# A change to a kernel

A Trainium2 kernel in raw Bass. Each change is traced through the code before it is run; then its result is given, and at the end why.

## The inputs

From the reference program:

~~~python
D_MODEL = 1024
BATCH = 1
SEQ = 256
DEPTH = 2
DEC_BATCH = 1
DEC_SEQ = 32
PAST_LEN = 512
CHUNK = 64
HEAD_DIM = 64
A_HEADS = 4
IDX_HEADS = 8
IDX_DIM = 32
TOPK_MAX = 256
B_GROUPS = 4
B_CHUNK = 128
C_HEADS = 4
D_HEADS = 4
BRANCH_WIDTH = 4 * HEAD_DIM
N_BRANCH = 4
D_FF = 2816
CONV_W = 3
Q_BLOCK = 128
ROPE_THETA = 10000.0
EPS = 1e-6
F_BIAS_INIT = 2.0
IN_SIZES = (A_HEADS * HEAD_DIM, A_HEADS * HEAD_DIM, A_HEADS * HEAD_DIM,
            IDX_HEADS * IDX_DIM, IDX_DIM, IDX_HEADS,
            B_GROUPS * HEAD_DIM, B_GROUPS * HEAD_DIM,
            C_HEADS * HEAD_DIM, C_HEADS * HEAD_DIM, C_HEADS * HEAD_DIM, C_HEADS,
            D_HEADS * HEAD_DIM, D_HEADS * HEAD_DIM, D_HEADS * HEAD_DIM)
IN_COLS = sum(IN_SIZES)
kernel_name = 'hybrid_streaming_encoder_step'
~~~

The reference program's inputs, by name, type and shape:

~~~text
x_prompt: float32 [1, 256, 1024]
x_sample: float32 [1, 32, 1024]
cache_a_k: float32 [2, 1, 512, 4, 64]
cache_a_v: float32 [2, 1, 512, 4, 64]
cache_a_kidx: float32 [2, 1, 512, 32]
cache_c_k: float32 [2, 1, 512, 4, 64]
cache_c_v: float32 [2, 1, 512, 4, 64]
cache_c_logf: float32 [2, 1, 512, 4]
cache_d_k: float32 [2, 1, 512, 4, 64]
cache_d_v: float32 [2, 1, 512, 4, 64]
state_ffn_conv: float32 [2, 1, 2, 5632]
c_prompt: float32 [1, 1024]
c_sample: float32 [1, 1024]
norm1_g: float32 [2, 1024]
norm2_g: float32 [2, 1024]
w_mod: float32 [2, 1024, 6144]
b_mod: float32 [2, 6144]
w_in: float32 [2, 1024, 3116]
f_bias: float32 [2, 4]
lnv_g: float32 [2, 256]
lnv_b: float32 [2, 256]
w_spatial: float32 [2, 4, 128, 128]
b_spatial: float32 [2, 4, 128]
w_branch: float32 [2, 4, 256, 1024]
w_gate: float32 [2, 1024, 4096]
b_gate: float32 [2, 4096]
w_out: float32 [2, 1024, 1024]
w_up: float32 [2, 1024, 5632]
w_conv: float32 [2, 3, 5632]
b_conv: float32 [2, 5632]
w_down: float32 [2, 2816, 1024]
final_g: float32 [1024]
~~~

## The kernel

This version passes the check below. Parts that the changes do not touch are left out, as marked.

~~~python
from contextlib import ExitStack
import concourse.bass as bass
from concourse import mybir
F32 = mybir.dt.float32
F32R = mybir.dt.float32r
ALU = mybir.AluOpType
ACT = mybir.ActivationFunctionType
X = mybir.AxisListType.X
P = 128
DM = 1024
DEPTH = 2
TP, TS = 256, 32
T = TP + TS
# ... lines 14 to 19 left out
KT = DM // P
FT = FF // P
# ... lines 22 to 36 left out
PIECE = 1024
NMOD = 48
MOD_A = 16
MOD_A_PAIRS, MOD_PAIRS = MOD_A // 2, NMOD // 2
MOD_B_PAIRS = MOD_PAIRS - MOD_A_PAIRS
MOD_BLOCKS = NMOD // 4
Q_IN, Q_GATE, Q_BRANCH, Q_OUT, Q_UP = 0, 26, 58, 66, 74
# ... lines 44 to 46 left out
IN_CHUNKS = ((0, 1), (1, 3), (3, 5), (5, 7), (7, 8), (8, 8))
# ... lines 48 to 96 left out
NSPLIT = Q_DOWN + KT * 3
NPIECE = NMOD + NSPLIT
RING = 4
AHEAD = 3
NI, NU = 6, 4
C_ID, C_ONE = 0, P
C_EPS = 2 * P
C_QS = C_EPS + 8
# ... lines 105 to 112 left out
NCONST = C_HALF + 2
# ... lines 114 to 116 left out
V_CB = V_CONV + 3 * 2 * FT
# ... lines 118 to 123 left out
CC = T + 2
GAP = 2 + TP
UPB, SILB, PRODB = 0, 4, 6
def encoder(nc, x_fm, mod_first, mod_vecs, c_fm, stream, vecs, consts, final_g, keys_t, vals, kidx_t, logf_past, w_sp_t,
            y_fm, o_proj, o_ki, o_vb, o_logf, o_conv):
    with ExitStack() as ctx:
# ... lines 130 to 142 left out
        raw, _, _ = place("raw", [P, RING, PIECE], F32)
        whi, _, _ = place("whi", [P, RING, PIECE], F32R)
        wlo, _, _ = place("wlo", [P, RING, PIECE], F32R)
        cst, _, _ = place("cst", [P, NCONST], F32)
        vec, _, _ = place("vec", [P, NVEC], F32)
        x, _, _ = place("x", [P, KT, T], F32)
        work, work_at, _ = place("work", [P, KT, T], F32)
        hh, _, _ = place("hh", [P, KT, CC], F32R)
        hl, _, _ = place("hl", [P, KT, CC], F32R)
        oh, _, _ = place("oh", [P, KT, CC], F32R)
        ol, _, _ = place("ol", [P, KT, CC], F32R)
# ... lines 154 to 161 left out
        first, _, n = place("first", [P, MOD_A, PIECE], F32, at=proj_at)
# ... lines 163 to 200 left out
        mod, _, _ = place("mod", [P, NMOD, 2], F32)
        mvec, _, _ = place("mvec", [P, DEPTH * NMV], F32)
        norm_a, _, _ = place("norm_a", [P, 2, KT, 2], F32)
# ... lines 204 to 206 left out
        rstd, _, _ = place("rstd", [P, T], F32)
        shifts, _, _ = place("shifts", [P, NI, 2], F32)
        ctx.enter_context(nc.sbuf_tensor("fence", [P, top[0] - base + 64], mybir.dt.uint8))
        ps = ctx.enter_context(nc.psum_tensor("ps", [P, 8, 512], F32))
        flat = ps[:].rearrange("p b n -> p (b n)")
        def sem(name):
            return ctx.enter_context(nc.semaphore(name))
        per_layer = {}
        def signal(name, n):
            per_layer[name] = n
            return sem(name)
        raw_loaded = [sem(f"raw_loaded{s}") for s in range(RING)]
        bank_free = [sem(f"bank_free{b}") for b in range(2)]
        TILES2 = (DOWN_TILE + KT) // 2
        start_loaded = sem("start_loaded")
        consts_loaded = sem("consts_loaded")
        y_stored = sem("y_stored")
        vecs_loaded = signal("vecs_loaded", 3 * 16)
        kix_loaded = signal("kix_loaded", 16)
        kv_d_loaded = signal("kv_d_loaded", 2 * 16)
        kv_c_loaded = signal("kv_c_loaded", 2 * 16)
        kv_a_loaded = signal("kv_a_loaded", 2 * 16)
# ... lines 229 to 234 stand in the diff
        hi_ready = signal("hi_ready", NSPLIT)
        lo_ready = signal("lo_ready", NSPLIT)
        piece_done = signal("piece_done", NSPLIT + 24)
        rows_taken = signal("rows_taken", 2)
        rows_turned = signal("rows_turned", 2)
        mod_ready = signal("mod_ready", 2)
        squared = signal("squared", 2 * KT)
        squares_added = signal("squares_added", 2 * KT)
        sums_ready = signal("sums_ready", 2)
        rstd_guess = signal("rstd_guess", 2)
        x_scaled = signal("x_scaled", 2 * KT)
        h_scaled = signal("h_scaled", 2 * KT)
        hh_ready = signal("hh_ready", 2 * KT)
        hl_ready = signal("hl_ready", 2 * KT)
        uh_ready = signal("uh_ready", 2 * KT)
        ul_ready = signal("ul_ready", 2 * KT)
        in_scaled = signal("in_scaled", NI)
# ... lines 252 to 315 left out
        fah_ready = signal("fah_ready", FT)
        fal_ready = signal("fal_ready", FT)
        c_ready, c_exp, c_sig = sem("c_ready"), sem("c_exp"), sem("c_sig")
        y_ready = sem("y_ready")
        fin = [sem(f"final{i}") for i in range(6)]
# ... lines 321 to 327 stand in the diff
            return l * n + ((n if k is None else k) + start_at.get(signal.name, 0))
        def taken(l, tiles):
            return l * TILES2 + (tiles + 1)
        def slot_for(l, piece):
            return (l * NSPLIT + piece) % RING
        def loaded(l, piece, more=0):
            at = l * NSPLIT + piece
            return more + 16 * sum(len(parts_of(n % NSPLIT)) for n in range(at % RING, at + 1, RING))
        def mod_pairs(l):
            return MOD_PAIRS if l + 1 < DEPTH else MOD_B_PAIRS
        act_own, dve_own = sem("act_own"), sem("dve_own")
# ... lines 339 to 344 left out
        def split_at(n):
            return [q for q in range(AHEAD, Q_OUT + AHEAD) if max(done(q - RING), 0) == n]
# ... lines 347 to 354 left out
        @block.sync
        def _(sp):
            rounds = stream.rearrange("l (r s) p n -> l r s p n", s=2)
            sp.dma_start(cmod[:, :, 0:2], c_fm).then_inc(c_loaded, 16)
# ... lines 359 to 369 stand in the diff
                        sp.dma_start(raw[:, slot + j, :], rounds[l, pair, j]).then_inc(raw_loaded[slot + j], 16)
                def load_piece(q):
                    slot = slot_for(l, q)
                    if l or q >= RING:
                        sp.wait_ge(lo_ready, upto(l, lo_ready, q - RING + 1))
                    for tile, a, e, c in parts_of(q):
                        o = raw[:, slot, c * P:(c + e - a) * P]
                        if tile[0] == "branch":
                            w = stream[l, NMOD + NIN + 4 * KT + 2 * BRANCHES[tile[1]] + tile[2] // 4]
                            n = tile[2] % 4 * P
                            sp.dma_start(o.rearrange("p (k n) -> p k n", n=P),
                                         w.rearrange("p (k n) -> p k n", k=2)[:, a:e, n:n + P]).then_inc(raw_loaded[slot], 16)
# ... lines 382 to 388 stand in the diff
                    sp.dma_start(fg[:], final_g).then_inc(consts_loaded, 16)
                sp.wait_ge(bank_free[0], taken(l, 0))
                sp.wait_ge(bank_free[1], taken(l, 0))
                sp.wait_ge(mod_ready, upto(l, mod_ready, 0))
# ... lines 393 to 395 left out
                def split_rounds(a, b, at):
                    with sp.Fori(0, (b - a) // 2) as r:
                        for i in range(2):
                            sp.wait_ge(lo_ready, upto(l, lo_ready, r * 4 + 2 * (a + i) - 2))
                            load(r * 2 + at // 2 + a + i, slot_for(l, 2 * (a + i)))
                def load_mod(n):
                    sp.wait_ge(mod_read, upto(l, mod_read, n))
# ... lines 403 to 406 left out
                for q in range(RING, Q_OUT):
# ... lines 408 to 426 left out
                    if q == first_store:
                        sp.wait_ge(roped, upto(l, roped))
                        sp.wait_ge(f_ready, upto(l, f_ready))
                        sp.sem_inc(settled, 1)
# ... lines 431 to 441 left out
            for k in range(0, KT, 2):
                sp.wait_ge(y_ready, k // 2 + 1)
                sp.dma_start(y_fm[:, k:k + 2, :], work[:, k:k + 2, :]).then_inc(y_stored, 16)
# ... lines 445 to 448 left out
        def _(pool):
            for s in (*bank_free, lo_ready, piece_done, tail_stored):
                pool.sem_inc(s, 1)
            for l in range(DEPTH):
                def low(slot, q):
                    pool.wait_ge(hi_ready, upto(l, hi_ready, q + 1))
                    nc.gpsimd.tensor_tensor(wlo[:, slot, :], raw[:, slot, :], whi[:, slot, :].bitcast(F32),
                                                  ALU.subtract).then_inc(lo_ready, 1)
                def lows(a, b):
                    n = (b - a) // RING
                    if n:
                        with pool.Fori(0, n) as r:
                            for j in range(RING):
                                low(slot_for(l, a + j), r * RING + (a + j))
                    for q in range(a + n * RING, b):
                        low(slot_for(l, q), q)
                def norm_low(n, a=0, b=KT):
                    high, dst, src, w = (hh, hl, work, T) if n == 1 else (oh, ol, hup, CC)
                    for k in range(a, b):
                        pool.wait_ge(hh_ready, upto(l, hh_ready, (n - 1) * KT + k + 1))
                        nc.gpsimd.tensor_tensor(dst[:, k, 0:w], src[:, k, :], high[:, k, 0:w].bitcast(F32),
                                                ALU.subtract).then_inc(hl_ready, 1)
                def lows_and_norm(q, n, steps):
                    for pieces, a, b in steps:
                        lows(q, q + pieces)
                        q += pieces
                        norm_low(n, a, b)
# ... lines 476 to 485 stand in the diff
        @block.tensor
        def _(pe):
            mm = nc.tensor.matmul
            ident = cst[:, C_ID:C_ID + P]
# ... lines 490 to 492 left out
            def mod_quad(bank, j, half, pieces):
                for g in range(4):
                    at = 32 * (4 * half + g)
                    i = mm(ps[32 * g:32 * g + 32, bank, :], cpad[:, at + 30 - 2 * j:at + 62 - 2 * j],
                           pieces[g // 2][:, (g % 2) * 512:(g % 2 + 1) * 512], start=(j + half == 0), stop=True,
                           skip_group_check=True)
                i.then_inc(mod_read, 1)
            def mod_turn(bank, blocks, taken_rows):
                pe.wait_ge(rows_taken, taken_rows)
                for m in range(4):
                    i = mm(ps[:, bank, m * 32:m * 32 + 2 * blocks], mod_rows[:, m * P:(m + 1) * P],
                           sel[:, 0:2 * blocks], start=True, stop=True, skip_group_check=True)
                i.then_inc(rows_turned, 1)
            def sum_squares(l, n):
# ... lines 507 to 519 stand in the diff
                    m = n - MOD_B_PAIRS
                    if m == 0:
                        pe.wait_ge(mod_ready, upto(l, mod_ready, 1))
                    k = n if m < 0 else m
                    mod_quad(MOD_BANK, k // 2, k % 2, [mraw[:, i, :] for i in range(2)])
                def product(out, slot, wcols, terms, ready=None, before=0):
                    n = len(terms)
                    for i, (k, high, low) in enumerate(terms):
                        if ready is not None:
                            pe.wait_ge(ready, upto(l, ready, before + i + 1))
                        a, b = k * P * wcols[0] + wcols[1] * P, k * P * wcols[0] + wcols[1] * P + P
                        mm(out, whi[:, slot, a:b], high, start=(i == 0 and wcols[2]), stop=False)
                        mm(out, whi[:, slot, a:b], low, start=False, stop=False)
                        last = mm(out, wlo[:, slot, a:b], high, start=False, stop=(i == n - 1 and wcols[3]))
                    return last
                h_terms = [(k, hh[:, k, 0:T], hl[:, k, 0:T]) for k in range(KT)]
# ... lines 536 to 543 left out
                def mixer_tile(n, out, terms, ready=None):
                    for i, (high, low) in enumerate(terms):
                        q, c = divmod(CHUNK0[n] + i, KT)
                        if i == 0 or c == 0:
                            pe.wait_ge(lo_ready, upto(l, lo_ready, q + 1))
# ... lines 549 to 554 left out
                    last.then_inc(piece_done, 1)
                pe.wait_ge(mod_ready, upto(l, mod_ready, 0))
                pe.sem_inc(settled, 1)
                def swap(n):
# ... lines 559 to 561 left out
                    pe.wait_ge(bank_free[t % 2], taken(l, t // 2 + 1))
# ... lines 563 to 569 left out
                    mm(ps[:, SWAP_BANK[n], 0:T], cst[:, perm:perm + P], proj[:, t, :], start=True, stop=True).then_inc(swapped, 1)
# ... lines 571 to 684 left out
                def sample_logits(n, k_t):
# ... lines 686 to 690 left out
                    else:
                        pe.wait_ge(kv_a_loaded, upto(l, kv_a_loaded))
                        pe.sem_inc(settled, 1)
# ... lines 694 to 746 left out
                def attend(n, k, q_t, k_t, v_t):
                    if k == 0:
                        pe.wait_ge(probs_tok, upto(l, probs_tok, 4 * n))
                        pe.wait_ge(roped, upto(l, roped))
                        pe.sem_inc(settled, 1)
# ... lines 752 to 773 left out
                def branch_tile(q):
# ... lines 775 to 778 left out
                    if j < 0:
                        pe.wait_ge(bank_free[TURN0[q] % 2], taken(l, TURN0[q] // 2))
# ... lines 781 to 786 left out
                    mixer_tile(q, ps[:, branch_bank(q), 0:T],
                               [(oh[:, 2 * i + k, 0:T], ol[:, 2 * i + k, 0:T]) for k in range(2)])
                for q, tile in enumerate(TILES):
                    if tile[0] == "branch":
                        if late(tile) >= 0:
# ... lines 792 to 815 stand in the diff
                        i.then_inc(piece_done, 1)
# ... lines 817 to 823 stand in the diff
                        swap(n)
                    if t == 6:
                        pe.wait_ge(bank_free[MISC % 2], taken(l, MISC // 2 + 1))
                        for b, (a, n) in enumerate(((0, P), (P, P), (TP, TS))):
                            i = mm(ps[0:n, 7, 8 * b:8 * b + IH], proj[WROW:WROW + IH, MISC, a:a + n],
# ... lines 829 to 833 left out
                    if t == 8:
                        pe.wait_ge(w_read, upto(l, w_read))
                        mm(ps[:, 7, 32:32 + IH], cst[0:TS, C_REP:C_REP + P], small[0:TS, 32:40], start=True, stop=True).then_inc(w_spread, 1)
# ... lines 837 to 850 left out
                    if t == 19:
                        pe.wait_ge(scored, upto(l, scored))
                        pe.wait_ge(bank_free[0], taken(l, NIN // 2 - 5))
                        pe.wait_ge(bank_free[1], taken(l, NIN // 2 - 5))
                        pe.sem_inc(settled, 1)
# ... lines 856 to 897 left out
                for m in range(KT):
                    t = OUT_TILE + m
                    pe.wait_ge(lo_ready, upto(l, lo_ready, Q_OUT + m + 1))
                    pe.wait_ge(bank_free[t % 2], taken(l, t // 2))
                    product(ps[:, t % 2, 0:T], slot_for(l, Q_OUT + m), (1, 0, True, True), merged_terms,
                            merged_l if m == 0 else None).then_inc(piece_done, 1)
                def up_piece(slot, q, bank, convolved_tiles, ready=None):
                    pe.wait_ge(lo_ready, upto(l, lo_ready, q + 1))
                    if convolved_tiles is not None:
                        pe.wait_ge(convolved, upto(l, convolved, convolved_tiles))
                    product(ps[:, bank, 2:2 + CC], slot, (1, 0, True, True), up_terms, ready, KT).then_inc(piece_done, 1)
                for j in range(NU):
                    pe.wait_ge(lo_ready, upto(l, lo_ready, Q_UP + j + 1))
# ... lines 911 to 916 left out
                    i.then_inc(piece_done, 1)
                pe.wait_ge(pads_ready, upto(l, pads_ready, 2))
                def up_highs_first(slot, q, bank, convolved_tiles, ready=None):
                    o = ps[:, bank, 2:2 + CC]
                    pe.wait_ge(hi_ready, upto(l, hi_ready, q + 1))
# ... lines 922 to 928 left out
                    pe.wait_ge(lo_ready, upto(l, lo_ready, q + 1))
                    for k, high, low in up_terms:
                        i = mm(o, wlo[:, slot, k * P:(k + 1) * P], high, start=False, stop=(k == KT - 1))
                    i.then_inc(piece_done, 1)
# ... lines 933 to 938 left out
                pe.sem_inc(settled, 1)
                for m in range(KT):
                    k0 = 0
                    t = DOWN_TILE + m
                    pe.wait_ge(bank_free[t % 2], taken(l, t // 2))
                    for c in range(3):
                        n = 3 * m + c
                        pe.wait_ge(lo_ready, upto(l, lo_ready, Q_DOWN + n + 1))
# ... lines 947 to 949 left out
                        product(ps[:, t % 2, 0:CC], slot_for(l, Q_DOWN + n), (1, 0, c == 0, c == 2), terms).then_inc(piece_done, 1)
                        k0 += DOWN_SPLIT[c]
            pe.wait_ge(squares_added, upto(DEPTH, squares_added, -1))
            mm(ps[:, 7, 0:T], cst[:, C_ONE:C_ONE + P], work[:, 0, :], start=True, stop=False)
            pe.wait_ge(squared, upto(DEPTH, squared, 0))
            mm(ps[:, 7, 0:T], cst[:, C_ONE:C_ONE + P], work[:, KT - 1, :], start=False, stop=True).then_inc(sums_ready, 1)
        @block.scalar
        def _(act):
            A = nc.scalar.activation
            eps = cst[:, C_EPS:C_EPS + 1]
            def exp_and_log():
                nc.scalar.preload_act_table_set("natural_log_exp_and_others")
            exp_and_log()
            act.wait_ge(c_loaded, 16)
            A(cmod[:, :, 2:4], cmod[:, :, 0:2], ACT.Exp, scale=-1.0).then_inc(c_exp, 1)
            act.wait_ge(x_loaded, 16)
# ... lines 966 to 972 stand in the diff
                    ins.then_inc(act_own, 1)
                    act.wait_ge(act_own, count[0] + at)
                def high(q):
                    slot = slot_for(l, q)
                    act.wait_ge(raw_loaded[slot], loaded(l, q))
                    if l or q >= RING:
                        act.wait_ge(piece_done, upto(l, piece_done, done(q - RING)))
                    else:
                        act.wait_ge(piece_done, upto(l, piece_done, 0))
                    A(whi[:, slot, :], raw[:, slot, :], ACT.Copy).then_inc(hi_ready, 1)
                def high_in_loop(r, q, k, step):
                    slot = slot_for(l, q)
                    act.wait_ge(raw_loaded[slot], loaded(l, q, r * (16 * step // RING)))
                    act.wait_ge(piece_done, upto(l, piece_done, r * step + k))
                    A(whi[:, slot, :], raw[:, slot, :], ACT.Copy).then_inc(hi_ready, 1)
# ... lines 988 to 994 left out
                def square(m, tile):
                    act.wait_ge(bank_free[tile % 2], taken(l, tile // 2 + 1))
                    A(work[:, m, :] if m else ps[:, 7, 0:T], x[:, m, :], ACT.Square).then_inc(squared, 1)
                def u_high(n, m):
                    u = oh if n == 1 else hh
                    for g, (a, b, o) in enumerate(((0, TP, 0), (TP, T, TP + 2))):
                        i = A(u[:, m, o:o + b - a], x[:, m, a:b], ACT.Copy, scale=norm_a[:, n - 1, m, g:g + 1])
                    i.then_inc(uh_ready, 1)
                def root(n):
                    act.wait_ge(sums_ready, upto(l, sums_ready, n))
                    in_order(A(rstd[:], ps[:, 7, 0:T], ACT.Ln, scale=1.0 / DM, bias=eps))
                    A(rstd[:], rstd[:], ACT.Exp, scale=-0.5).then_inc(rstd_guess, 1)
                def norm_high(n, a, b):
                    h, src, w = (hh, work, T) if n == 1 else (oh, hup, CC)
                    for k in range(a, b):
# ... lines 1010 to 1034 stand in the diff
                def take_gate(q, b, m):
                    g, t = KT * b + m, TURN0[q]
                    act.wait_ge(piece_done, upto(l, piece_done, q + 1))
                    if g - GB >= KT:
                        act.wait_ge(weighted, upto(l, weighted, g - GB - KT + 1))
                    elif g >= GB:
                        n = TURN0[branch_no(g - GB)]
                        act.wait_ge(bank_free[n % 2], taken(l, n // 2 + 1))
                    v = V_GATE + KT * BRANCHES[b] + m
                    A(gb[:, g % GB, :], ps[:, t % 2, 0:T], ACT.Sigmoid if g in DIRECT else ACT.Identity,
                      bias=vec[:, v:v + 1]).then_inc(bank_free[t % 2], 1)
                def sigmoid(a, b):
                    for g in (b - 2, b - 1):
                        n = TURN0[gate_no(g)]
                        act.wait_ge(bank_free[n % 2], taken(l, n // 2 + 1))
# ... lines 1050 to 1053 left out
                def rows_out(sample_bank, taken_out):
                    A(vt[:, 0:2, :], ps[:, 4, :].rearrange("p (c n) -> p c n", c=2), ACT.Copy)
                    A(vt[0:TS, 2, :], ps[0:TS, sample_bank, 0:256], ACT.Copy).then_inc(taken_out, 1)
                def soft_log(out, in_, logged):
                    in_order(A(out, in_, ACT.Abs))
                    in_order(A(out, out, ACT.Exp, scale=-1.0))
                    A(out, out, ACT.Ln, bias=1.0).then_inc(logged, 1)
# ... lines 1061 to 1070 left out
                def z_weights(h):
# ... lines 1072 to 1074 left out
                    A(d_wt[:, h % 2, :], ps[:, 2 + h % 2, :], ACT.Exp).then_inc(wt_ready, 1)
                def take_out(j, t):
                    A(oh[:, t, 0:T], ps[:, 6 + j, 0:T], ACT.Copy).then_inc(oh_ready, 1)
# ... lines 1078 to 1123 left out
                    if k == 10:
                        act.wait_ge(pv_done, upto(l, pv_done, 4 * n + 4))
                        for j in range(2):
                            take_out(j, 4 * (1 - n) + j)
                def merged_high(m):
# ... lines 1129 to 1135 stand in the diff
                        if tile[1] == NB - 1 and tile[2] + 1 in LAST_GROUPS.values():
                            group = {e: a for a, e in LAST_GROUPS.items()}[tile[2] + 1]
                            for m in range(group, tile[2] + 1):
                                merged_high(m)
                        continue
# ... lines 1141 to 1146 left out
                    if t == 8:
                        act.wait_ge(bank_free[0], taken(l, (BV + 2) // 2))
                        act.wait_ge(bank_free[1], taken(l, (BV + 2) // 2))
# ... lines 1150 to 1154 left out
                    if t == 13:
                        act.wait_ge(var_ready, upto(l, var_ready))
                        in_order(A(rstd[:], ps[:, 7, 0:T], ACT.Ln, scale=1.0 / 256, bias=eps))
                        A(rstd[:], rstd[:], ACT.Exp, scale=-0.5).then_inc(b_guess, 1)
                    if t == 14:
# ... lines 1160 to 1163 left out
                        A(fx, fx, ACT.Ln, bias=1.0).then_inc(f_log, 1)
# ... lines 1165 to 1181 left out
                    if t == 24:
                        act.wait_ge(znew_logw, upto(l, znew_logw))
                        A(d_new[:, 1, :].rearrange("p (b n) -> p b n", b=2), znew, ACT.Exp).then_inc(wnew_ready, 1)
# ... lines 1185 to 1198 left out
                        attend(0, t - 32, CQ)
                    if 42 < t <= 52:
                        attend(1, t - 42, AQ)
                    if t in BULK:
                        sigmoid(*BULK[t])
# ... lines 1204 to 1210 stand in the diff
                high(Q_OUT + AHEAD)
                act.wait_ge(merged_l, upto(l, merged_l))
                u_shift(2)
                for m in range(KT):
                    square(m, OUT_TILE + m)
                    u_high(2, m)
                    high(Q_OUT + m + 1 + AHEAD)
                    if m == 3:
                        exp_and_log()
                root(2)
                nc.scalar.preload_act_table_set("silu_and_others")
                def shift_up(j):
                    act.wait_ge(up_scaled, upto(l, up_scaled, j + 1))
                    for g, (a, n) in enumerate(((2, TP), (4 + TP, TS))):
# ... lines 1225 to 1232 left out
                def up_tile(p, odd, g, r):
# ... lines 1234 to 1241 left out
                    bank = up_bank(u) if r is None and p == 0 else UPB + u
                    A(conv[:, u, :], ps[:, bank, 2:2 + CC], ACT.Identity, scale=vec[:, at(V_CONV + 2 * 2 * FT + g * FT)],
                      bias=vec[:, at(V_CB + g * FT)])
                    ends = ps[:, bank:bank + 1, TP:TP + 68].rearrange("p o (s c) -> p o s c", s=2)[:, :, :, 0:2]
                    A(tail[:, at(g * FT)], ends, ACT.Copy).then_inc(tap_ready, 1)
# ... lines 1247 to 1254 left out
                def product_high(p, odd):
                    act.wait_ge(product_ready, upto(l, product_ready, p + 1))
                    A(fah[:, bass.ds(p, 1), :] if not isinstance(p, int) else fah[:, p:p + 1, :],
                            ps[:, PRODB + odd:PRODB + odd + 1, 0:CC], ACT.Copy).then_inc(fah_ready, 1)
# ... lines 1259 to 1294 left out
            act.wait_ge(sums_ready, upto(DEPTH, sums_ready, 1))
            A(rstd[:], ps[:, 7, 0:T], ACT.Ln, scale=1.0 / DM, bias=eps).then_inc(fin[2], 1)
            act.wait_ge(fin[2], 1)
            A(rstd[:], rstd[:], ACT.Exp, scale=-0.5).then_inc(fin[3], 1)
        @block.vector
        def _(dve):
# ... lines 1301 to 1308 left out
            V.tensor_tensor(cpad[:].rearrange("p (k n) -> p k n", n=32)[:, 0:KT, 30:32], cs, cmod[:, :, 0:2], ALU.mult).then_inc(c_sig, 1)
# ... lines 1310 to 1314 left out
            def add_square(l, n, k):
                at = (n - 2) * KT + k + 1
                dve.wait_ge(squared, upto(l, squared, at))
                if k == 0:
                    dve.sem_inc(squares_added, 1)
# ... lines 1320 to 1324 left out
            def mod_take(bank, pairs_read):
                dve.wait_ge(mod_read, pairs_read)
                V.tensor_copy(mod_rows[:], ps[:, bank, :]).then_inc(rows_taken, 1)
            def mod_add(bank, turned_rows, m0, blocks, at):
                dve.wait_ge(rows_turned, turned_rows)
                for m in range(4):
                    tiles = slice(m0 + m, m0 + 4 * blocks, 4)
                    i = V.tensor_tensor(mod[:, tiles, :],
                                        ps[:, bank, m * 32:m * 32 + 2 * blocks].rearrange("p (j g) -> p j g", g=2),
                                        mvec[:, at + m:at + 4 * blocks:4].unsqueeze(2).broadcast_to([P, blocks, 2]), ALU.add)
                i.then_inc(mod_ready, 1)
            def norm_scale(link, n, scale_at, g_at):
                link(V.tensor_scalar(norm_a[:, n], mod[:, scale_at:scale_at + KT, :], 1.0, None, ALU.add))
                link(V.tensor_tensor(norm_a[:, n], norm_a[:, n], mvec[:, g_at].unsqueeze(2).broadcast_to([P, KT, 2]), ALU.mult))
            dve.wait_ge(start_loaded, 16 * 2)
            quarter = lambda g: cst[:, C_ID + 32 * g:C_ID + 32 * g + 32]
# ... lines 1341 to 1344 left out
            V.tensor_reduce(quarters[:], cst[:, C_ID:C_ID + P].rearrange("p (g n) -> p g n", g=4), X, ALU.add).then_inc(c_ready, 1)
            dve.wait_ge(c_ready, 7)
            links = [7]
            def first_link(ins):
                links[0] += 1
                ins.then_inc(c_ready, 1)
                dve.wait_ge(c_ready, links[0])
            for k in range(KT):
# ... lines 1353 to 1367 stand in the diff
                    count[0] += 1
                    ins.then_inc(dve_own, 1)
                    dve.wait_ge(dve_own, count[0] + at)
                def affine(n, k, scaled):
                    for g, (a, b) in enumerate(((0, TP), (TP, T))):
                        o = work[:, k, a:b] if n == 1 else hup[:, k, a + 2 * g:b + 2 * g]
                        i = V.tensor_scalar(o, scaled[:, a:b], norm_a[:, n - 1, k, g:g + 1],
                                            mod[:, 24 * (n - 1) + k, g:g + 1], ALU.mult, ALU.add)
                    i.then_inc(h_scaled, 1)
                def normed(n, a, b):
                    half = [ps[:, bank, 2:2 + T] for bank in (6, 2 if n == 1 else 1)]
                    at = (n - 1) * KT
                    for k in range(a, b + 1):
                        if k < b:
                            if k > 1:
                                dve.wait_ge(h_scaled, upto(l, h_scaled, at + k - 1))
                            V.tensor_tensor(half[k % 2], x[:, k, :], ps[:, 7, 0:T], ALU.mult).then_inc(x_scaled, 1)
                        if k > a:
                            dve.wait_ge(x_scaled, upto(l, x_scaled, at + k))
                            affine(n, k - 1, half[(k - 1) % 2])
                def scale_tile(t, bank, at, scale):
                    dve.wait_ge(piece_done, upto(l, piece_done, done(t)))
                    j = t if t < Q_OUT else t - Q_UP
                    gap = ps[:, bank, at + TP:at + TP + 2]
                    if scale is None:
                        in_order(V.tensor_copy(shifts[:, j, :], gap))
                        st = V_ST + 2 * (j % 2) * FT + j // 2 * 2
                        V.tensor_copy(gap, vec[:, st:st + 2]).then_inc(state_in, 1)
                    else:
                        V.tensor_scalar(shifts[:, j, :], gap, scale, None, ALU.mult)
                    for a, b, c in ((0, TP, at), (TP, T, at + TP + 2)):
                        o = ps[:, bank, c:c + b - a]
                        i = V.tensor_tensor(o, o, rstd[:, a:b], ALU.mult)
                    i.then_inc(in_scaled if t < Q_OUT else up_scaled, 1)
                def add_back(m, tile, gate_at, cols):
# ... lines 1403 to 1405 left out
                    i.then_inc(bank_free[tile % 2], 1)
                def u_low(n, m, tile):
                    dve.wait_ge(bank_free[tile % 2], taken(l, tile // 2 + 1))
                    if m:
                        dve.wait_ge(ul_ready, upto(l, ul_ready, (2 - n) * KT + m))
                    in_order(V.tensor_copy(ps[:, 6, 0:T], x[:, m, :]))
# ... lines 1412 to 1415 left out
                    dve.wait_ge(uh_ready, upto(l, uh_ready, (2 - n) * KT + m + 1))
                    uh, ul = (oh, ol) if n == 1 else (hh, hl)
                    if m == 0:
                        V.tensor_tensor(ul[:, :, TP:TP + 2], mod[:, 24 * (n - 1):24 * (n - 1) + KT, :],
                                        uh[:, :, TP:TP + 2].bitcast(F32), ALU.subtract)
                    for g, (a, b, o) in enumerate(((0, TP, 0), (TP, T, TP + 2))):
# ... lines 1422 to 1446 stand in the diff
                    dve.wait_ge(swapped, upto(l, swapped, n + 1))
                    V.tensor_tensor(ps[:, b, 0:T], ps[:, b, 0:T], cst[:, sin:sin + T], ALU.mult)
                    in_order(V.tensor_tensor(scr[:, n % 2, :], proj[:, t, :], cst[:, cos:cos + T], ALU.mult))
                    V.tensor_tensor(proj[:, t, :], ps[:, b, 0:T], scr[:, n % 2, :], ALU.add).then_inc(roped, 1)
                parts = ((0, P, P), (P, 2 * P, P), (3 * P, PAST + TS, TS))
                def add_score(n):
# ... lines 1453 to 1458 left out
                    if h == 0:
                        V.tensor_scalar(s, d, w, None, ALU.mult).then_inc(scored, 1)
                    else:
                        dve.wait_ge(scored, upto(l, scored, n))
                        V.scalar_tensor_tensor(s, d, w, s, ALU.mult, ALU.add).then_inc(scored, 1)
                def choose(c, rounds, last=False):
# ... lines 1465 to 1467 left out
                    for _ in range(rounds):
                        dve.sem_inc(settled, 1)
                        in_order(V.max(best, s))
                        dve.sem_inc(settled, 1)
                        in_order(V.match_replace(s, best, s, TAKEN))
                    if last:
                        V.tensor_scalar(s, s, 0.5 * (TAKEN + INADMISSIBLE), MASKED, ALU.is_gt, ALU.mult).then_inc(chosen, 1)
                def take_low(j, t, k):
                    dve.wait_ge(oh_ready, upto(l, oh_ready, k + 1))
                    V.tensor_tensor(ol[:, t, 0:T], ps[:, 6 + j, 0:T], oh[:, t, 0:T].bitcast(F32), ALU.subtract).then_inc(ol_ready, 1)
# ... lines 1478 to 1802 left out
            count = [0]
# ... lines 1804 to 1814 left out
def _constants(np):
# ... lines 1816 to 1818 left out
    for at, width in ((C_PA, HD), (C_PI, IDX)):
        half = width // 2
# ... lines 1821 to 1832 left out
    for width, cos_at, sin_at in ((HD, C_COSA, C_SINA), (IDX, C_COSI, C_SINI)):
        half = width // 2
# ... lines 1835 to 1849 left out
def _layout(np, a):
# ... lines 1851 to 1856 left out
    mod = np.stack([w.reshape(4, 2, P, MOD_BLOCKS, 512).transpose(3, 0, 2, 1, 4).reshape(NMOD, P, PIECE)
# ... lines 1858 to 1862 left out
    stream = np.zeros((DEPTH, NPIECE, P, PIECE), np.float32)
# ... lines 1864 to 1889 left out
        stream[l] = np.concatenate([s[:NIN], mod[l, MOD_A:], mod[(l + 1) % DEPTH, :MOD_A], s[NIN:]])
# ... lines 1891 to 1932 left out
~~~

## The check

Each version is built for the chip and then run in the instruction-level simulator with its race detector on. The run must end, and the outputs must be finite and agree with the reference within bounds. A version can fail by a data race, a semaphore race, a deadlock, NaN or inf, wrong values, a read of memory that it has not written, or a refusal by the build. The simulator fills memory that was never written with NaN and refuses most reads of bytes that still belong to an earlier tile.

## Change 1, to the kernel above

~~~diff
--- before.py
+++ after.py
@@ -229,6 +229,8 @@
         proj_stored = signal("proj_stored", N_PROJ_STORES * 16)
         tail_stored = signal("tail_stored", 16)
         first_loaded = [sem(f"first_loaded{i}") for i in range(MOD_A_PAIRS)]
+        scale_known = sem("scale_known")
+        first_gap = sem("first_gap")
         c_loaded, x_loaded = sem("c_loaded"), sem("x_loaded")
         mod_loaded = signal("mod_loaded", 2 * 16 * MOD_PAIRS)
         mod_read = signal("mod_read", MOD_PAIRS)
@@ -321,7 +323,7 @@
         start_at = {"lo_ready": 1, "piece_done": 1, "tail_stored": 1}
         start_at["squared"] = KT
         start_at["squares_added"] = KT
-        start_at.update(mod_read=MOD_A_PAIRS, rows_taken=1, rows_turned=1, mod_ready=1)
+        start_at.update(mod_read=MOD_A_PAIRS, rows_taken=2, rows_turned=2, mod_ready=2, uh_ready=KT, ul_ready=KT)
         settled = sem("settled")
         def upto(l, signal, k=None):
             n = per_layer[signal.name]
@@ -359,11 +361,13 @@
             def load_first(a, b):
                 for i in range(a, b):
                     sp.dma_start(first[:, i, :], mod_first[i]).then_inc(first_loaded[i // 2], 16)
-            load_first(0, 8)
             sp.dma_start(x[:], x_fm).then_inc(x_loaded, 16)
             sp.dma_start(cst[:, 0:EARLY_CONST], consts[:, 0:EARLY_CONST]).then_inc(start_loaded, 16)
             sp.dma_start(mvec[:], mod_vecs[:, 0:DEPTH * NMV]).then_inc(start_loaded, 16)
-            load_first(8, MOD_A)
+            load_first(MOD_A // 2, MOD_A)
+            load_first(0, 5)
+            sp.dma_start(raw[:, 0, :], stream[0, 0]).then_inc(raw_loaded[0], 16)
+            load_first(5, MOD_A // 2)
             for l in range(DEPTH):
                 def load(pair, slot):
                     for j in range(2):
@@ -382,7 +386,7 @@
                         else:
                             w = stream[l, stream_of(q) if tile[0] == "piece" else NMOD + NIN + KT * BRANCHES[tile[1]] + tile[2]]
                             sp.dma_start(o, w[:, a * P:e * P]).then_inc(raw_loaded[slot], 16)
-                for q in range(RING if l == 0 else 2 * RING):
+                for q in range(1 - l, RING + RING * l):
                     load_piece(q)
                 if l == 0:
                     sp.dma_start(cst[:, EARLY_CONST:], consts[:, EARLY_CONST:]).then_inc(consts_loaded, 16)
@@ -476,10 +480,8 @@
                         pool.sem_inc(settled, 1)
                     return q
                 if l == 0:
-                    pool.wait_ge(hl_ready, upto(l, hl_ready, KT))
-                    q = Q_IN + 2
-                else:
-                    q = lows_and_norm(Q_IN + AHEAD, 1, ((3, 0, 1), (1, 1, 4), (1, 4, KT)))
+                    lows(Q_IN, Q_IN + AHEAD)
+                q = lows_and_norm(Q_IN + AHEAD, 1, ((3, 0, 1), (1, 1, 4), (1, 4, KT)))
                 lows(q, Q_UP + AHEAD)
                 q = lows_and_norm(Q_UP + AHEAD, 2, ((2, 0, KT),))
                 lows(q, NSPLIT + (AHEAD if l + 1 < DEPTH else 0))
@@ -507,13 +509,15 @@
                 pe.wait_ge(squares_added, upto(l, squares_added, (n - 1) * KT))
                 mm(ps[:, 7, 0:T], cst[:, C_ONE:C_ONE + P], work[:, 0, :], start=True, stop=True).then_inc(sums_ready, 1)
             pe.wait_ge(c_sig, 1)
-            for n in range(MOD_A_PAIRS):
-                if n == 5:
-                    pe.wait_ge(start_loaded, 16 * 2)
-                    sum_squares(0, 1)
-                pe.wait_ge(first_loaded[n], 16 * 2)
-                mod_quad(0, n // 2, n % 2, [first[:, 2 * n + i, :] for i in range(2)])
-            mod_turn(0, MOD_A // 4, 1)
+            half = MOD_A_PAIRS // 2
+            for bank, pairs in enumerate((range(half, MOD_A_PAIRS), range(half))):
+                for i, n in enumerate(pairs):
+                    if (bank, i) == (0, 2):
+                        pe.wait_ge(start_loaded, 16 * 2)
+                        sum_squares(0, 1)
+                    pe.wait_ge(first_loaded[n], 16 * 2)
+                    mod_quad(bank, i // 2, i % 2, [first[:, 2 * n + c, :] for c in range(2)])
+                mod_turn(bank, half // 2, bank + 1)
             for l in range(DEPTH):
                 def mod_pair(n):
                     pe.wait_ge(mod_loaded, upto(l, mod_loaded, 32 * (n + 1)))
@@ -792,24 +796,14 @@
                             branch_tile(q)
                         continue
                     t = slot_of(tile)
-                    if l == 0 and t == 1:
-                        continue
-                    if l == 0 and t == 0:
-                        pe.wait_ge(lo_ready, upto(l, lo_ready, 2))
-                        for b in range(2):
-                            pe.wait_ge(bank_free[b], taken(l, 0))
-                        for k, high, low in h_terms:
-                            pe.wait_ge(hl_ready, upto(l, hl_ready, k + 1))
-                            for b in range(2):
-                                i = product(ps[:, b, 0:T], b, (1, 0, k == 0, k == KT - 1), [(k, high, low)])
-                                if k == KT - 1:
-                                    i.then_inc(piece_done, 1)
-                        continue
-                    if l and t < NI:
+                    if t < NI:
                         pe.wait_ge(lo_ready, upto(l, lo_ready, q + 1))
                         pe.wait_ge(bank_free[t % 2], taken(l, t // 2))
                         o = ps[:, t % 2, 0:CC]
-                        if t == 0:
+                        if l == 0 and t == 0:
+                            pe.wait_ge(ul_ready, upto(0, ul_ready, 0))
+                            pe.wait_ge(first_gap, 2)
+                        if l and t == 0:
                             i = first_tile(o, slot_for(l, q), 1)
                         else:
                             i = product(o, slot_for(l, q), (1, 0, True, True), u_terms[1])
@@ -817,7 +811,7 @@
                     else:
                         pe.wait_ge(bank_free[TURN0[q] % 2], taken(l, TURN0[q] // 2))
                         mixer_tile(q, ps[:, TURN0[q] % 2, 0:T], [(hh[:, k, 0:T], hl[:, k, 0:T]) for k in range(KT)],
-                                   hl_ready if l and t == NI else None)
+                                   hl_ready if t == NI else None)
                     if TILES[q + 1:q + 2] and TILES[q + 1][0] == "branch" and late(TILES[q + 1]) < 0:
                         branch_tile(q + 1)
                     for n in SWAP_AT.get(t, ()):
@@ -966,7 +960,16 @@
             for k in range(KT):
                 A(work[:, k, :] if k else ps[:, 7, 0:T], x[:, k, :], ACT.Square).then_inc(squared, 1)
             act.wait_ge(start_loaded, 16 * 2)
-            count = [0]
+            act.wait_ge(sums_ready, 1)
+            A(rstd[:], ps[:, 7, 0:T], ACT.Ln, scale=1.0 / DM, bias=eps).then_inc(act_own, 1)
+            act.wait_ge(act_own, 1)
+            A(rstd[:], rstd[:], ACT.Exp, scale=-0.5).then_inc(rstd_guess, 1)
+            act.wait_ge(scale_known, 1)
+            for k in range(KT):
+                for g, (a, b, o) in enumerate(((0, TP, 0), (TP, T, TP + 2))):
+                    i = A(oh[:, k, o:o + b - a], x[:, k, a:b], ACT.Copy, scale=norm_a[:, 0, k, g:g + 1])
+                i.then_inc(uh_ready, 1)
+            count = [1]
             for l in range(DEPTH):
                 def in_order(ins, at=0):
                     count[0] += 1
@@ -1010,25 +1013,27 @@
                         act.wait_ge(h_scaled, upto(l, h_scaled, (n - 1) * KT + k + 1))
                         A(h[:, k, 0:w], src[:, k, :], ACT.Copy).then_inc(hh_ready, 1)
                 def take_scaled(t):
-                    act.wait_ge(in_scaled, upto(l - 1, in_scaled, t + 1))
+                    act.wait_ge(in_scaled, upto(l, in_scaled, t + 1))
                     for g, (a, b, c) in enumerate(((0, TP, 0), (TP, T, TP + 2))):
                         i = A(proj[:, t, a:b], ps[:, t % 2, c:c + b - a], ACT.Identity, scale=cst[:, C_QS + t:C_QS + t + 1],
                               bias=shifts[:, t, g:g + 1])
                     i.then_inc(bank_free[t % 2], 1)
                 if l == 0:
-                    root(1)
-                    for q in range(AHEAD):
+                    high(0)
+                    high(1)
+                    act.wait_ge(mod_ready, upto(0, mod_ready, 0))
+                    A(oh[:, :, TP:TP + 2], mod[:, 0:KT, :], ACT.Copy).then_inc(first_gap, 1)
+                    for q in range(2, AHEAD + 2):
                         high(q)
-                    norm_high(1, 0, KT)
                 else:
                     high(AHEAD)
                     root(1)
                     high(AHEAD + 1)
-                    for t in range(NI):
-                        take_scaled(t)
-                        if t + 2 < NI:
-                            high(AHEAD + t + 2)
-                        norm_high(1, *IN_CHUNKS[t])
+                for t in range(NI):
+                    take_scaled(t)
+                    if t + 2 < NI:
+                        high(AHEAD + t + 2)
+                    norm_high(1, *IN_CHUNKS[t])
                 def take_proj(t, bank):
                     act.wait_ge(piece_done, upto(l, piece_done, t + 1))
                     A(proj[:, t, :], ps[:, bank, 0:T], ACT.Copy, scale=cst[:, C_QS + t:C_QS + t + 1]).then_inc(bank_free[bank], 1)
@@ -1129,7 +1134,7 @@
                     act.wait_ge(merged, upto(l, merged, m + 1))
                     A(oh[:, MERGED_AT[m], 0:T], ps[:, branch_bank(branch_no(KT * (NB - 1) + m)), 0:T], ACT.Copy).then_inc(merged_h, 1)
                 for q, tile in enumerate(TILES):
-                    if l == 0 or q >= NI:
+                    if q >= NI:
                         for p in split_at(q):
                             high(p)
                     if tile[0] == "branch":
@@ -1204,7 +1209,7 @@
                     if t == 33:
                         act.wait_ge(f_ready, upto(l, f_ready))
                     if tile[0] == "in":
-                        if l == 0 or t >= NI:
+                        if t >= NI:
                             take_proj(t, t % 2)
                     else:
                         take_gate(q, *tile[1:])
@@ -1353,15 +1358,22 @@
                 add_square(0, 1, k)
             dve.wait_ge(rstd_guess, upto(0, rstd_guess, 1))
             newton(first_link, DM)
-            for k in range(KT):
-                V.tensor_tensor(work[:, k, :], x[:, k, :], rstd[:], ALU.mult).then_inc(x_scaled, 1)
-            mod_take(0, MOD_A_PAIRS)
-            for q in range(2):
-                dve.wait_ge(hi_ready, upto(0, hi_ready, q + 1))
-                V.tensor_tensor(wlo[:, q, :], raw[:, q, :], whi[:, q, :].bitcast(F32), ALU.subtract).then_inc(lo_ready, 1)
-            mod_add(0, 1, 0, MOD_A // 4, 0)
+            mod_take(0, MOD_A_PAIRS // 2)
+            mod_add(0, 1, KT, MOD_A // 8, KT)
             dve.wait_ge(mod_ready, 1)
             norm_scale(first_link, 0, KT, slice(M_G1, M_G1 + KT))
+            dve.sem_inc(scale_known, 1)
+            for k in range(KT):
+                dve.wait_ge(uh_ready, k + 1)
+                for g, (a, b, o) in enumerate(((0, TP, 0), (TP, T, TP + 2))):
+                    i = V.scalar_tensor_tensor(ol[:, k, o:o + b - a], x[:, k, a:b], norm_a[:, 0, k, g:g + 1],
+                                               oh[:, k, o:o + b - a].bitcast(F32), ALU.mult, ALU.subtract)
+                i.then_inc(ul_ready, 1)
+            mod_take(1, MOD_A_PAIRS)
+            mod_add(1, 2, 0, MOD_A // 8, 0)
+            dve.wait_ge(mod_ready, 2)
+            dve.wait_ge(first_gap, 1)
+            V.tensor_tensor(ol[:, :, TP:TP + 2], mod[:, 0:KT, :], oh[:, :, TP:TP + 2].bitcast(F32), ALU.subtract).then_inc(first_gap, 1)
             count = [0]
             for l in range(DEPTH):
                 def in_order(ins, at=0):
@@ -1422,25 +1434,16 @@
                         i = V.scalar_tensor_tensor(ul[:, m, o:o + b - a], ps[:, 6, a:b], norm_a[:, n - 1, m, g:g + 1],
                                                    uh[:, m, o:o + b - a].bitcast(F32), ALU.mult, ALU.subtract)
                     i.then_inc(ul_ready, 1)
-                def first_low(k):
-                    dve.wait_ge(hh_ready, upto(l, hh_ready, k + 1))
-                    V.tensor_tensor(hl[:, k, 0:T], work[:, k, :], hh[:, k, 0:T].bitcast(F32), ALU.subtract).then_inc(hl_ready, 1)
                 if l == 0:
-                    for k in range(KT):
-                        dve.wait_ge(x_scaled, upto(l, x_scaled, k + 1))
-                        affine(1, k, work[:, k, :])
-                        if k:
-                            first_low(k - 1)
-                    first_low(KT - 1)
                     dve.wait_ge(consts_loaded, 16 * 2)
                 else:
                     dve.wait_ge(rstd_guess, upto(l, rstd_guess, 1))
                     newton(in_order, DM)
-                    for t in range(NI):
-                        scale_tile(t, t % 2, 0, cst[:, C_QS + t:C_QS + t + 1])
-                        if t == 0:
-                            in_order(V.tensor_copy(ps[:, 7, 0:T], rstd[:]))
-                        normed(1, *IN_CHUNKS[t])
+                for t in range(NI):
+                    scale_tile(t, t % 2, 0, cst[:, C_QS + t:C_QS + t + 1])
+                    if t == 0:
+                        in_order(V.tensor_copy(ps[:, 7, 0:T], rstd[:]))
+                    normed(1, *IN_CHUNKS[t])
                 def rotate(n):
                     t, b = ROPED[n], SWAP_BANK[n]
                     cos, sin = (C_COSI, C_SINI) if n < ROPED_EARLY else (C_COSA, C_SINA)
~~~

### Trace

1. Hunks in order.
- a. New semaphores `scale_known`, `first_gap`.
- b. `start_at`: `rows_taken`, `rows_turned`, `mod_ready` go to 2; `uh_ready`, `ul_ready` go to 8.
- c. SP: x, cst, mvec load first, then `first` 8..15, 0..4, a new load of `raw[:, 0, :]`, then 5..7.
- d. SP piece loop becomes `range(1 - l, RING + RING * l)`.
- e. Pool: layer 0 does `lows(0, 3)` and the common `lows_and_norm`.
- f. PE: mod quads in two halves, banks 0 and 1, two `mod_turn`s.
- g. PE: layer-0 tiles 0..5 use `product` on `u_terms[1]`, with waits on `ul_ready` and `first_gap`.
- h. `hl_ready` at `t == NI` in both layers.
- i. ACT prologue: root, `oh` highs, `count = [1]`.
- j. `take_scaled` uses `upto(l, ...)`; the layer-0 highs and the gap copy change.
- k, l. `high` and `take_proj` only for index >= NI.
- m. DVE prologue: two `mod_take`/`mod_add`, `ol` lows, the gap low.
- n. DVE layer 0 uses `scale_tile` and `normed`.

2. Hunks c, d. For l=0 the loop gives q=1,2,3; for l=1 `range(0, 8)`, as before. The new DMA adds 16 to `raw_loaded[0]`. `loaded(0, 0)` is 16 × len(parts_of(0)). `parts_of` and `stream_of` are left out; `_layout` puts `s[:NIN]` first in the stream, so `stream[0, 0]` is input tile 0, one full piece. Every `first` piece 0..15 is loaded once, so each `first_loaded[n]` reaches 32.

3. Hunk f. half=4. Bank 0 takes pairs 4..7 (j=0,0,1,1; half=0,1,0,1), and `start=(j + half == 0)` holds on the first quad of each bank. `mod_turn(0, 2, 1)` waits `rows_taken>=1`; `mod_take(0, 4)` waits `mod_read>=4`. `mod_add(0, 1, 8, 2, 8)`: tiles `slice(8+m, 16, 4)`, two blocks, mvec 8+m and 12+m. These are the scale rows that `norm_scale` reads at KT. `mod_add(1, 2, 0, 2, 0)` fills tiles 0..7. `sum_squares(0, 1)` waits `squares_added>=8`, which DVE reaches without PE.

4. Can `mod_take(1, 8)` overwrite `mod_rows` while turn 0 reads it? DVE waited `rows_turned>=1` in the first `mod_add`, an increment on the last matmul of turn 0, and the Trainium skill (PSUM) states matmuls complete in program order. Turn 1 overwrites bank 1 after `rows_taken>=2`, raised by the copy out of bank 1. Both orders hold.

5. Hunk b. The prologue gives `mod_read` 8, `rows_taken` 2, `rows_turned` 2, `mod_ready` 2, matching the starts. `upto(0, mod_ready, 0)`=2 is the second `mod_add`. `uh_ready`: 8 in the prologue; `u_low(2, m)` in layer 0 waits 8+m+1, met by `u_high(2, m)`; `u_low(1, m)` waits 8+8+m+1. `ul_ready` runs the same way, and `upto(0, ul_ready, 0)`=8. Increments are single-engine and waited in sequence.

6. Hunk j, `in_scaled`. Layer 0 now raises it 6 times, so layer 1 waits 6+t+1; before, `upto(0, ..)` gave t+1 with no layer-0 increments. The count fits. Does PE wait on `in_scaled` anywhere? No printed line does; left-out lines cannot be checked.

7. Hunk i. `rstd` root moved out of `root(1)`: `act_own` reaches 1 and `count=[1]` makes the next `in_order` wait 2. `rstd_guess` reaches 1 and DVE's `newton` waits for it. ACT reads `norm_a[:, 0]` after `scale_known>=1`. That increment is a plain `sem_inc`, but it follows `dve.wait_ge(c_ready, links[0])` in `first_link`, which waits for the completion of the last `norm_scale` op. The chain is closed. `x` was covered by `x_loaded`.

8. Hunk m, `ol` lows. Each k waits `uh_ready>=k+1` before reading `oh[:, k]`; `norm_a` is DVE's own, linked; DVE's read of `x` is ordered through ACT's increments. Columns 0:256 and 258:290 are written; the gap 256:258 remains.

9. The gap. ACT waits `mod_ready>=2`, writes `oh[:, :, 256:258]`, raises `first_gap` to 1. DVE waits `mod_ready>=2` (its own write of `mod`) and `first_gap>=1`, writes the `ol` gap, raises it to 2. PE waits for 2. The second increment needs the first, so no wait is ambiguous. All 290 columns of `oh`/`ol` are written before tile 0.

10. Deadlock in the prologue? ACT: `scale_known` needs turn 0 only. DVE's lows need ACT's highs, which precede `high(0)`. `high(0)` waits `piece_done>=1`, given by Pool's initial increment. ACT's `mod_ready>=2` needs DVE, which needs only PE's quads. No cycle.

11. Weight ring, layer 0. ACT: highs 0,1,2,3,4; `high(4)` reuses slot 0 and waits `piece_done` for `done(0)`, tile 0, which needs lo 0, `ul_ready` 8 and `first_gap` 2, all earlier. `raw` for q=4 needs `lo_ready>=2`. Then t=0..3 give highs 5..8, and `split_at(6)` gives q with done(q-4)=6. Is piece 9 skipped? In layer 1 the passing code ran 3,4,5..8 and then `split_at(q>=6)`; with `piece_done` waits using `t + 1` for tile t (`take_proj`), done(5)=6 selects q=9. The sequence continues. `high(5)` needs tile 1, which needs `bank_free[1]>=1` and lo 1 only.

12. Pool: lows 0..2, then 3,4,5, `norm_low` k=0, low 6, k=1..3, low 7, k=4..7. ACT's `norm_high` chunks (0,1),(1,3),(3,5),(5,7),(7,8). Low 7 waits k=3, produced at t=2; tile 7 is later. `hl_ready` gets 8 from Pool, replacing the removed `first_low`.

13. Bank reuse. Tile 0 writes bank 0, last read by the first `mod_add`; PE waits `mod_ready>=2` in the layer head, which also covers bank 1. `proj` shares bytes with `first`: `take_scaled(0)` follows tile 0, after all quads completed.

14. `work` and bank 7. `affine(1, 0)` writes `work[:, 0]`, read by `sum_squares`; DVE waited `rstd_guess`, downstream of `sums_ready`. The copy into bank 7 follows ACT's Ln read by the same chain. `rstd` from `newton` is linked before `scale_tile`. Removed with the old block: waits on `hi_ready`, `x_scaled`, `hh_ready`, whose users went too. `normed` raises `x_scaled` 8 times, as the removed loop did.

15. `high(0)` formerly followed `root(1)`; it reads only `raw` and writes `whi`, with its own waits. `scale_tile` reads `cst[:, C_QS+t]` after `start_loaded`, which DVE waited for in its prologue; `take_scaled` reads it after ACT's own `start_loaded` wait. ACT's gap copy writes F32R from F32 by `Copy`, legal on SBUF like the other highs.

16. Weighing. No printed line shows a race, miscount or cycle. The riskiest new access is PE's read of the `oh`/`ol` gap in tile 0, closed by `pe.wait_ge(first_gap, 2)`; next is ACT's read of `norm_a`, closed by the link before `scale_known`. The version should pass.

Verdict before the run: it passes the check (chance of passing: 72 in 100).

### Result

The version passed the check.

## Why change 1 passed

A near version deadlocked:

~~~text
DeadlockException: Deadlock detected!
simulate(): machine quiescent with 58 timeline(s) still parked — deadlock:
  core 0 I-1000: parked on SemWait { wait: SyncWait { sync_type: semaphore, id: 143, ant_name: Some("hl_ready"), wait_mode: sem_ge_imm, wait_value: Some(1), wait_reg: None }, receive_overhead_ns: 29 }
  core 0 I-10019: parked on SemWait { wait: SyncWait { sync_type: semaphore, id: 132, ant_name: Some("piece_done"), wait_mode: sem_ge_imm, wait_value: Some(2), wait_reg: None }, receive_overhead_ns: 7 }
[cut]
~~~

From that version to this one:

~~~diff
--- before.py
+++ after.py
@@ -797,17 +797,4 @@
                         continue
                     t = slot_of(tile)
-                    if l == 0 and t == 1:
-                        continue
-                    if l == 0 and t == 0:
-                        pe.wait_ge(lo_ready, upto(l, lo_ready, 2))
-                        for b in range(2):
-                            pe.wait_ge(bank_free[b], taken(l, 0))
-                        for k, high, low in h_terms:
-                            pe.wait_ge(hl_ready, upto(l, hl_ready, k + 1))
-                            for b in range(2):
-                                i = product(ps[:, b, 0:T], b, (1, 0, k == 0, k == KT - 1), [(k, high, low)])
-                                if k == KT - 1:
-                                    i.then_inc(piece_done, 1)
-                        continue
                     if t < NI:
                         pe.wait_ge(lo_ready, upto(l, lo_ready, q + 1))
~~~

The weakest place was PE's first tile in layer 0. The change reverses the dependency there. `hl_ready` now comes from Pool's `norm_low`, which waits on `hh_ready` from `norm_high`. That waits on `h_scaled` from `normed`, and DVE reaches `normed` only after `scale_tile(0, ...)` waits on `piece_done` for tile 0.

The near version kept the old block `if l == 0 and t == 0:`, in which PE runs `pe.wait_ge(hl_ready, upto(l, hl_ready, k + 1))` before raising `piece_done`. For k=0 that value is 1. Tile 0's `piece_done` value is 2, since `start_at` adds 1. The message shows both waits: `hl_ready` at 1 (I-1000, likely PE) and `piece_done` at 2 (I-10019, likely DVE's `scale_tile` or ACT's `high(4)`). The removed `first_low` and old `affine` loop had supplied `hl_ready` without any tile.

In the passing version tile 0 takes the `if t < NI:` path. It waits on `lo_ready`, `bank_free`, `ul_ready` at 8 and `first_gap` at 2, none of which needs a tile's `piece_done` increment. `hl_ready` is first waited at `t == NI`.

The rule comes from the code: a `wait_ge` needs an increment that does not depend on the waiter's later work. The near version would hang on a chip as well (not run).

The trace in hindsight. Step 10 says "only" falsely twice, with no effect on the verdict. `scale_known` also needs `rstd_guess`, and so PE's `sum_squares`. The second `mod_add` also needs ACT's `uh_ready` and PE's second `mod_turn`. Steps 10 to 12 decided it, showing tile 0 needs `lo_ready`, `ul_ready` 8 and `first_gap` 2 (its `bank_free` wait is met by Pool's first increment), while `hl_ready` comes later through Pool. The trace never set out the cycle that the deleted PE block would close. Step 2 rested on the left-out `parts_of` and `stream_of`. Step 11 inferred `done(5)=6` from `take_proj`, with `done` left out. Steps 9 and 13 took the operands of `u_terms[1]` and the place of `proj` from names. Step 14 assumed `newton` links its writes. The pass settles these doubts, and step 6's, for the simulator's run.

To carry over. When a change moves the producer of a semaphore behind a PE tile's completion, find every PE wait on that semaphore, special-case blocks included. Check that none stands before the increment the producer now needs.
